# A change to a kernel

A Trainium2 kernel in raw Bass. Each change is traced through the code before it is run; then its result is given, and at the end why.

## The inputs

From the reference program:

~~~python
D_MODEL = 1024
BATCH = 1
SEQ = 1024
DEPTH = 1
DEC_BATCH = 8
DEC_SEQ = 8
PAST_LEN = 1024
PAGE_SIZE = 128
HEAD_DIM = 64
N_ATT_HEADS = 8
ATT_WIDTH = N_ATT_HEADS * HEAD_DIM
N_ML_HEADS = 8
ML_WIDTH = N_ML_HEADS * HEAD_DIM
DIL_GROUPS = ((128, 1), (512, 4), (2048, 16))
W_MAX = max(w for w, _ in DIL_GROUPS)
ML_CHUNK = 64
CONV_W = 4
N_MEM = 256
N_X_HEADS = 4
X_HEAD_DIM = D_MODEL // N_X_HEADS
D_FF = -(-8 * D_MODEL // (3 * 256)) * 256
RMS_EPS = 1e-6
NEG_INIT = -1e30
PROJ_SPLITS = (ATT_WIDTH, ATT_WIDTH, ATT_WIDTH, 2 * ML_WIDTH, ML_WIDTH, ML_WIDTH, N_ML_HEADS, N_ML_HEADS)
N_IN = sum(PROJ_SPLITS)
kernel_name = 'hybrid_dilated_attn_mlstm_decoder_step'
~~~

The reference program's inputs, by name, type and shape:

~~~text
x_prompt: float32 [1, 1024, 1024]
x_sample: float32 [8, 8, 1024]
mem_prompt: float32 [1, 256, 1024]
cache_win_k: float32 [8, 1024, 8, 64]
cache_win_v: float32 [8, 1024, 8, 64]
cache_mem_k: float32 [8, 256, 4, 256]
cache_mem_v: float32 [8, 256, 4, 256]
state_conv: float32 [8, 3, 1024]
state_mlstm_C: float32 [8, 8, 64, 64]
state_mlstm_n: float32 [8, 8, 64]
state_mlstm_m: float32 [8, 8]
g_mix: float32 [1024]
w_in: float32 [1024, 3600]
conv_w: float32 [4, 1024]
conv_b: float32 [1024]
b_ig: float32 [8]
b_fg: float32 [8]
b_og: float32 [512]
g_attn_out: float32 [512]
g_mlstm_out: float32 [512]
w_out: float32 [1024, 1024]
g_cross: float32 [1024]
g_mem: float32 [1024]
w_cq: float32 [1024, 1024]
w_ck: float32 [1024, 1024]
w_cv: float32 [1024, 1024]
w_co: float32 [1024, 1024]
g_ffn: float32 [1024]
w_gate: float32 [1024, 2816]
w_up: float32 [1024, 2816]
w_down: float32 [2816, 1024]
g_final: float32 [1024]
~~~

## The kernel

This version passes the check below. Parts that the changes do not touch are left out, as marked.

~~~python
from contextlib import ExitStack
import numpy as np
import concourse.bass as bass
from concourse import mybir
F32 = mybir.dt.float32
F32R = mybir.dt.float32r
ALU = mybir.AluOpType
ACT = mybir.ActivationFunctionType
AX_X = mybir.AxisListType.X
P = 128
D = 1024
KB = D // P
SEQ = 1024
DB, DT = 8, 8
NS = DB * DT
N = SEQ + NS
TT = 9
PAST = 1024
H, HD = 8, 64
NP = H // 2
AW = H * HD
NMEM, XH, XD = 256, 4, 256
# ... lines 23 to 27 left out
CHUNKS = ((0, 384), (384, 384), (768, 320))
NC = SEQ // P
G_MIX, G_CROSS, G_MEM, G_FFN, G_FINAL = 0, 8, 16, 24, 32
G_ATT, G_ML, CONV_W, CONV_B, B_OG, N_PAR = 40, 44, 48, 80, 88, 92
# ... lines 32 to 44 left out
    for pair in range(DB // 2):
# ... lines 46 to 68 left out
def build(nc, A, O):
    with ExitStack() as ctx:
        def sem(name):
            return ctx.enter_context(nc.semaphore(name))
        PS = ctx.enter_context(nc.psum_tensor("psum", [P, 8, 512], F32))
        BASE = 16512
        AT = {"ident": 0, "ones": 128, "params_T": 256, "eps": 352, "small": 360, "sample_q_wide": 512,
              "sample_k_new": 2560, "sample_v_new": 2816, "scratch": 3328, "weights": 7680, "x_hi": 13824, "x_lo": 22528,
              "wide": 31232, "end": 52992}
        def sb(name, *shape, at=None, dt=F32):
            at = AT[name] if at is None else at
            return nc.alloc_sbuf_tensor_at(name, list(shape), dt, offset=BASE + 4 * at)
        HB = sb("wide", P, AT["end"] - AT["wide"])
        XT0 = sb("residual_T_first", P, KB * N, at=AT["wide"])
        BIG = KB * N
        XTF = sb("residual_T", P, KB * N, at=AT["wide"] + BIG + 4352)
        XHI, XLO = (sb(n, P, KB * N, dt=F32R) for n in ("x_hi", "x_lo"))
        XN = sb("work_1", P, KB * N, at=AT["x_hi"])
        XW = sb("work_2", P, KB * N, at=AT["x_lo"])
        WRT = sb("weights_work", P, 6144, at=AT["weights"])
        RAW = sb("weights_raw", P, 2 * KB * P, at=AT["weights"])
        WHI = sb("weights_hi", P, 2 * KB * P, at=AT["weights"] + 2 * KB * P, dt=F32R)
        WLO = sb("weights_lo", P, 2 * KB * P, at=AT["weights"] + 4 * KB * P, dt=F32R)
        GHI = sb("hidden_hi", P, 6 * N, at=AT["wide"], dt=F32R)
        GLO = sb("hidden_lo", P, 6 * N, at=AT["wide"] + 6 * N, dt=F32R)
        SC = sb("scratch", P, 4352)
        IDENT = sb("ident", P, P)
        ONES = sb("ones", P, P)
        PAR = sb("params_T", P, N_PAR)
        EPSC = sb("eps", P, 1)
# ... lines 99 to 103 left out
        def cut(t, start, *shape):
            n = int(np.prod(shape))
            v = t[:, start:start + n]
            if len(shape) == 2:
                return v.rearrange("p (a b) -> p a b", b=shape[1])
            if len(shape) == 3:
                return v.rearrange("p (a b c) -> p a b c", b=shape[1], c=shape[2])
            return v
        XT = cut(XTF, 0, KB, N)
        x0 = cut(XT0, 0, KB, N)
        xn = cut(XN, 0, KB, N)
        xhi, xlo = cut(XHI, 0, KB, N), cut(XLO, 0, KB, N)
        cat = cut(HB, 0, KB, N)
        raw = cut(RAW, 0, 2, KB, P)
        whi, wlo = cut(WHI, 0, 2, KB, P), cut(WLO, 0, 2, KB, P)
        ghi, glo = cut(GHI, 0, 6, N), cut(GLO, 0, 6, N)
        nsq = cut(SC, 0, 2, N)
        nacc = cut(SC, 2 * N, N)
        nr = cut(SC, 3 * N, N)
        silu_g = cut(SC, 0, 2, N)
        phase_done = sem("phase_done")
        act_step, dve_step, pool_step = sem("act_step"), sem("dve_step"), sem("pool_step")
        w_landed = [sem(f"w_landed{i}") for i in range(2)]
        w_high, w_split = sem("w_high"), sem("w_split")
        n_high, n_half, n_low = sem("norm_high"), sem("norm_product"), sem("norm_low")
        z_ready, z_taken = sem("z_ready"), sem("z_taken")
        sq_ready, sq_summed, bcast_ready, rnorm_ready, norm_done = (
            sem("sq_ready"), sem("sq_summed"), sem("bcast_ready"), sem("rnorm_ready"),
            sem("norm_done"))
# ... lines 133 to 139 left out
        class Chain:
# ... lines 141 to 146 left out
            def meet(self):
                self.phase += 1
                self.eng.drain().then_inc(phase_done, 1)
# ... lines 150 to 196 stand in the diff
                for w, part in ((whi, 0), (whi, 1), (wlo, 0)):
                    for c, (t0, n) in enumerate(chunks):
# ... lines 199 to 205 stand in the diff
                    pe.wait_ge(z_taken, i * 2 + (n0 - ffn_blocks + s - 1))
                products(s, x, nk, chunks, before).then_inc(z_ready, 1)
# ... lines 208 to 230 stand in the diff
                nc.scalar.activation(nsq[:, (j0 + k) % 2, 0:cols], src[:, k, 0:cols], ACT.Square).then_inc(sq_ready, 1)
            act.wait_ge(bcast_ready, r0 + 1)
            chain = chains["act"]
            for c, (t0, w) in enumerate(CHUNKS):
                w = min(w, cols - t0)
                if w > 0:
                    last = nc.scalar.activation(nr[:, t0:t0 + w], PS[:, c, 0:w], ACT.Ln, bias=EPSC[:, 0:1],
                                                scale=1.0 / (nb * P))
            chain(last)
# ... lines 240 to 246 stand in the diff
                dve.wait_ge(sq_ready, j0 + k + 1)
                if k:
                    dve.wait_ge(sq_summed, j0 + k)
                    nc.vector.tensor_tensor(nacc[:, 0:cols], nacc[:, 0:cols], nsq[:, (j0 + k) % 2, 0:cols],
                                            ALU.add).then_inc(sq_summed, 1)
                else:
                    nc.vector.tensor_copy(nacc[:, 0:cols], nsq[:, (j0 + k) % 2, 0:cols]).then_inc(sq_summed, 1)
            meanwhile()
            dve.wait_ge(rnorm_ready, r0 + 1)
            def scaled(k, out):
                return nc.vector.scalar_tensor_tensor(out=out, in0=src[:, k, 0:cols], scalar=PAR[:, gain + k:gain + k + 1],
                                                      in1=nr[:, 0:cols], op0=ALU.mult, op1=ALU.mult)
            if not isinstance(dst, tuple):
                for k in range(nb):
                    last = scaled(k, dst[:, k, 0:cols])
                last.then_inc(norm_done, 1)
                return
            hi, lo = dst
            dve.wait_ge(sq_summed, j0 + nb)
            for k in range(nb + 1):
                if k < nb:
                    if k >= 2:
                        dve.wait_ge(n_low, s0 + k - 1)
                    scaled(k, nsq[:, k % 2, 0:cols]).then_inc(n_half, 1)
                if k:
                    dve.wait_ge(n_high, s0 + k)
                    nc.vector.tensor_tensor(lo[:, k - 1, 0:cols], nsq[:, (k - 1) % 2, 0:cols], hi[:, k - 1, 0:cols].bitcast(F32),
                                            ALU.subtract).then_inc(n_low, 1)
            dve.wait_ge(n_low, s0 + nb)
# ... lines 276 to 283 stand in the diff
                    mm = nc.tensor.matmul(PS[:, c, 0:w], ONES[:, :], nacc[:, t0:t0 + w], start=True, stop=True)
            mm.then_inc(bcast_ready, 1)
        def normed(pe, r0, s0):
            def before(k):
                if k == 0:
                    pe.wait_ge(rnorm_ready, r0 + 1)
                pe.wait_ge(n_low, s0 + k + 1)
            return before
# ... lines 292 to 334 left out
        aq, ak, av = (cut(HB, BIG + j * NP * N, NP, N) for j in range(3))
        akv = cut(HB, BIG + NP * N, 2 * NP, N)
        vtok = cut(HB, NP * N, TT - 1, AW)
        xt_stored, xt_back = sem("xt_stored"), sem("xt_back")
        AW0 = BIG + 2 * NP * N
# ... lines 340 to 346 stand in the diff
        k_stored = [sem(f"k_stored{i}") for i in range(4)]
        def kv_turn_tensor(pe):
            for g in range(2 * TT):
                t, which = g // 2, g % 2
# ... lines 351 to 356 left out
        def kv_turn_scalar(act):
            act.wait_ge(xt_stored, 16)
            for g in range(2 * TT):
                t, which = g // 2, g % 2
# ... lines 361 to 414 left out
        UNITS = [(h, qb) for h in range(H) for qb in range(NC)]
        GROUPS = [(u, g) for u, (h, qb) in enumerate(UNITS) for g in range((qb + 4) // 4)]
        after = {u: sum(1 for v, _ in GROUPS if v <= u) for u in range(len(UNITS))}
# ... lines 418 to 489 left out
            def take(u):
                h, qb = UNITS[u]
                for g in range((qb + 4) // 4):
                    n = after[u - 1] + g if u else g
                    w = min(4, qb + 1 - 4 * g) * P
                    act.wait_ge(pt_ready, n + 1)
                    if g == 0 and u >= 2:
                        act.wait_ge(o_ready, u - 1)
                    nc.scalar.activation(prob_T[u % 2][:, 512 * g:512 * g + w], PS[:, 4 + n % 2, 0:w], ACT.Copy).then_inc(pt_taken, 1)
# ... lines 499 to 521 left out
        qk = cut(HB, BIG, 2 * NP, N)
        mv = cut(HB, BIG + 2 * NP * N, NP, N)
        sig_o = cat[:, NP:2 * NP, :]
# ... lines 525 to 536 left out
        cols = cut(XN, ML0 + 2824, TT, 4, H)
        colx = cut(XN, ML0 + 3112, TT, 3, H)
        dec = cut(XN, ML0 + 3328, NP, NC + DB)
        bgate = cut(XN, ML0 + 3392, 2)
        mrow = cut(XN, ML0 + 3404, NC + DB)
        dkrow = cut(XN, ML0 + 3420, NC + DB)
# ... lines 543 to 554 stand in the diff
        conv_x = cut(XW, 0, KB, DB, 11)
        state_rows = cut(XW, 704, D)
# ... lines 557 to 565 left out
        def ml_tables(sp):
            sp.wait_ge(phase_done, 4 * PH["ml_proj"])
            with nc.allow_non_contiguous_dma(reason="small tables and columns"):
                for dst, src in ((head_sel.rearrange("p a b -> p (a b)"), A["head_sel"]),
                                 (pair_sel[0:H].rearrange("p a b -> p (a b)"), A["pair_sel"]),
# ... lines 571 to 577 stand in the diff
        gw_zeroed, gw_high, gw_split = sem("gw_zeroed"), sem("gw_high"), sem("gw_split")
        def gates_split(dve):
            dve.wait_ge(gw_landed, 32)
            nc.vector.tensor_copy(whi[:, 0], gate_w).then_inc(gw_high, 1)
            dve.wait_ge(gw_high, 1)
            nc.vector.tensor_tensor(wlo[:, 0], gate_w, whi[:, 0].bitcast(F32), ALU.subtract).then_inc(gw_split, 1)
        def gates_tensor(pe):
            pe.wait_ge(gw_split, 1)
            products(0, (xhi, xlo), KB, CHUNKS).then_inc(gate_ready, 1)
# ... lines 587 to 600 stand in the diff
            for g in range(TT + 5):
# ... lines 602 to 1217 left out
        mem_T = cut(HB, 2048, KB, NMEM)
        mvT = cut(HB, 4096, KB, NMEM)
# ... lines 1220 to 1230 stand in the diff
            for g in range(4):
                t, half = g // 2, g % 2
# ... lines 1233 to 1235 left out
        def mem_turn_vector(dve):
            for g in range(4):
# ... lines 1238 to 1243 stand in the diff
                for j in range(4):
                    mm = nc.tensor.transpose(PS[:, g, j * P:(j + 1) * P], src[:, 4 * half + j, t * P:(t + 1) * P], IDENT[:, :])
                mm.then_inc(mkv_turned, 1)
        def mkv_turn_scalar(act):
            for g in range(8):
                dst, t, half = (mk_tok, mv_tok)[g // 4], g % 4 // 2, g % 2
# ... lines 1250 to 1256 left out
        cq = cat
# ... lines 1258 to 1299 left out
            def high(t):
                act.wait_ge(xo_ready, t + 1)
                nc.scalar.activation(xhi[:, :, t * P:(t + 1) * P], PS[:, 6:8, :].rearrange("p a (j n) -> p (a j) n", j=4), ACT.Copy)\
                    .then_inc(xo_high, 1)
# ... lines 1304 to 1330 left out
            def low(t):
                dve.wait_ge(xo_high, t + 1)
                nc.vector.tensor_tensor(xlo[:, :, t * P:(t + 1) * P], out8, xhi[:, :, t * P:(t + 1) * P].bitcast(F32), ALU.subtract)\
                    .then_inc(xo_taken, 1)
# ... lines 1335 to 1435 left out
        def xsample_scalar(act):
# ... lines 1437 to 1446 left out
            for quad in range(2):
# ... lines 1448 to 1459 left out
                for k in range(KB):
                    out, src = sample_out(quad, k, xhi)
                    last = nc.scalar.activation(out, src, ACT.Copy)
                last.then_inc(yo_high, 1)
        def xsample_vector(dve):
            for quad in range(2):
# ... lines 1466 to 1471 left out
                nc.vector.tensor_scalar(yl[:, :], yl[:, :], xrec[:, 0:1], None, ALU.mult).then_inc(yn_ready, 1)
                dve.wait_ge(yo_high, quad + 1)
                for k in range(KB):
# ... lines 1475 to 1481 stand in the diff
                    pe.wait_ge(w_split, i * 2 + (n0 + s + 1))
                    if first:
# ... lines 1484 to 1534 stand in the diff
        def out_tensor(pe):
# ... lines 1536 to 1551 left out
        def out_store(sp):
# ... lines 1553 to 1558 left out
                    sp.dma_start(O["y_s"].rearrange("b t d -> (b t) d"), yst[0:NS, t % 4, :]).then_inc(y_stored[t % 4], 16)
# ... lines 1560 to 1567 stand in the diff
        count = 0
        for name, blocks in (("aq", 4), ("akv", 8), ("qk", 8), ("mv", 4), ("mo", 4), ("out", 8), ("mk", 8), ("mv2", 8), ("cq", 8),
                             ("co", 8), *((f"{x}{g}", 2 * n if x == "ffn" else KB) for g, n in enumerate(FGROUPS) for x in ("ffn", "down"))):
# ... lines 1571 to 1582 stand in the diff
            load_inputs(sp)
            win = A["w_in"]
# ... lines 1585 to 1605 left out
            sp.wait_ge(phase_done, 4 * PH["win"])
            sp.dma_start(XTF[:, :], XT_DRAM).then_inc(xt_back, 16)
            proj_load(sp, [w_view(A["w_out"])], 8, NB["out"])
# ... lines 1609 to 1616 stand in the diff
                proj_load(sp, [w_view(A[w], q0 * P) for w in ("w_gate", "w_up")], 2 * nb, NB[f"ffn{g}"])
                proj_load(sp, [w_view(A["w_down"], 0, q0 * P, nb)], KB, NB[f"down{g}"], nb)
# ... lines 1619 to 1621 left out
        @block.tensor
        def _(pe):
# ... lines 1624 to 1631 stand in the diff
            c.meet()
# ... lines 1633 to 1638 left out
            proj_tensor(pe, (xhi, xlo), 8, NB["qk"])
            proj_tensor(pe, (xhi, xlo), 4, NB["mv"])
            proj_tensor(pe, (xhi, xlo), 4, NB["mo"])
# ... lines 1642 to 1655 left out
            norm_tensor(pe, 4, N, *J["att"])
            norm_tensor(pe, 4, N, *J["ml"])
            proj_tensor(pe, (xhi, xlo), 8, NB["out"], before_first=normed(pe, J["ml"][1], J["att"][2]))
# ... lines 1659 to 1686 stand in the diff
        @block.scalar
# ... lines 1688 to 1705 stand in the diff
            c.meet()
# ... lines 1707 to 1712 left out
            chunk_scalar(act, [NC])
# ... lines 1714 to 1742 stand in the diff
        @block.vector
# ... lines 1744 to 1753 stand in the diff
            c.meet()
# ... lines 1755 to 1763 stand in the diff
            c.meet()
# ... lines 1765 to 1772 left out
            c.meet()
# ... lines 1774 to 1817 stand in the diff
                elif name == "conv_state":
# ... lines 1819 to 1856 left out
~~~

## The check

Each version is built for the chip and then run in the instruction-level simulator with its race detector on. The run must end, and the outputs must be finite and agree with the reference within bounds. A version can fail by a data race, a semaphore race, a deadlock, NaN or inf, wrong values, a read of memory that it has not written, or a refusal by the build. The simulator fills memory that was never written with NaN and refuses most reads of bytes that still belong to an earlier tile. The race detector takes semaphore waits and drains, with what follows from them, as order. Queue order serves between TensorE's matmuls and transposes, except in the row-tile case below; on another engine it does not order a compute instruction's write after an earlier compute instruction's read, whatever the distance. It also counts as data races, when nothing orders them, two engines on one PSUM bank and 32-partition quadrant, reads included; two matmuls from different row tiles of one tiling mode into one bank and quadrant; and two Pool instructions in which different Q7 cores both read or both write the same 16 partitions, the cores being counted from each operand's start partition. A wait on an engine's compute instruction covers its earlier compute instructions. Most reads of SBUF or PSUM bytes last written under another tensor's name are refused, padding included.

## Change 1, to the kernel above

~~~diff
--- before.py
+++ after.py
@@ -150,47 +150,48 @@
                 self.eng.wait_ge(phase_done, 4 * self.phase)
         def w_view(w, c0=0, r0=0, nk=KB):
             return w[r0:r0 + nk * P, :].rearrange("(k p) n -> p k n", p=P)[:, :, c0:]
-        def proj_load(sp, views, blocks, n0, nk=KB):
+        def proj_load(sp, views, blocks, n0, nk=KB, start=0):
             m = len(views)
-            def block(i, s):
-                c = i * 2 + s if m == 1 else i
-                sp.dma_start(raw[:, s, 0:nk], views[s % m][:, :, bass.ds(c * P, P)]).then_inc(w_landed[s], 16)
-            if n0 == 0:
-                block(0, 0)
-                block(0, 1)
-            with sp.Fori(1 if n0 == 0 else 0, blocks // 2) as i:
-                for s in range(2):
-                    sp.wait_ge(w_split, i * 2 + (n0 + s - 1))
-                    block(i, s)
-        def split_block(dve, i, s, n0, nk, first=False):
-            dve.wait_ge(w_landed[s], i * 16 + (16 * (n0 // 2) + 16))
-            if not first:
-                dve.wait_ge(z_ready, i * 2 + (n0 + s - 1))
-            nc.vector.tensor_copy(whi[:, s, 0:nk, :], raw[:, s, 0:nk, :]).then_inc(w_high, 1)
-            dve.wait_ge(w_high, i * 2 + (n0 + s + 1))
-            nc.vector.tensor_tensor(wlo[:, s, 0:nk, :], raw[:, s, 0:nk, :], whi[:, s, 0:nk, :].bitcast(F32), ALU.subtract)\
+            for j in range(start, blocks):
+                b = n0 + j
+                if b >= 2:
+                    sp.wait_ge(w_split, b - 1)
+                sp.dma_start(raw[:, b % 2, 0:nk], views[j % m][:, :, (j // m) * P:(j // m + 1) * P]).then_inc(w_landed[b % 2], 16)
+        def split_at(dve, b, nk=KB):
+            w = b % 2
+            dve.wait_ge(w_landed[w], 16 * (b // 2 + 1))
+            if b >= 2:
+                dve.wait_ge(z_ready, b - 1)
+            nc.vector.tensor_copy(whi[:, w, 0:nk, :], raw[:, w, 0:nk, :]).then_inc(w_high, 1)
+            dve.wait_ge(w_high, b + 1)
+            nc.vector.tensor_tensor(wlo[:, w, 0:nk, :], raw[:, w, 0:nk, :], whi[:, w, 0:nk, :].bitcast(F32), ALU.subtract)\
                 .then_inc(w_split, 1)
-        def split_first(dve, n0, nk=KB):
-            split_block(dve, 0, 0, n0, nk, n0 == 0)
-            split_block(dve, 0, 1, n0, nk, n0 == 0)
-        def proj_split(dve, blocks, n0, start=0):
-            with dve.Fori(start, blocks // 2) as i:
-                split_block(dve, i, 0, n0, KB)
-                split_block(dve, i, 1, n0, KB)
-        def proj_split_add(dve, dst, blocks, n0, nk=KB, split_next=lambda: None):
-            def add(i, s):
-                dve.wait_ge(z_ready, i * 2 + (n0 + s + 1))
+        def take(dve, dst, j, b, nr, scale, chunks):
+            dve.wait_ge(z_ready, b + 1)
+            for c, (t0, w) in enumerate(chunks):
+                out, src, r = dst[:, j, t0:t0 + w], PS[:, 3 * (b % 2) + c, 0:w], nr[:, t0:t0 + w]
+                if scale is None:
+                    last = nc.vector.tensor_tensor(out, src, r, ALU.mult)
+                else:
+                    last = nc.vector.scalar_tensor_tensor(out=out, in0=src, scalar=scale, in1=r, op0=ALU.mult, op1=ALU.mult)
+            last.then_inc(z_taken, 1)
+        def proj_split_take(dve, dst, blocks, n0, nr, ahead, scale=None, chunks=CHUNKS):
+            for j in range(blocks):
+                if j + 2 < blocks + ahead:
+                    split_at(dve, n0 + j + 2)
+                take(dve, dst, j, n0 + j, nr, scale, chunks)
+        def proj_split_add(dve, dst, blocks, n0, nk=KB, split_next=lambda s: None, after=lambda j: None):
+            for j in range(blocks):
+                if j + 2 < blocks:
+                    split_at(dve, n0 + j + 2, nk)
+                else:
+                    split_next(j + 2 - blocks)
+                dve.wait_ge(z_ready, n0 + j + 1)
                 for c, (t0, w) in enumerate(CHUNKS):
-                    out = dst[:, bass.ds(i * 2 + s, 1), t0:t0 + w]
-                    last = nc.vector.tensor_tensor(out, PS[:, 3 * s + c:3 * s + c + 1, 0:w], out, ALU.add)
+                    out = dst[:, j, t0:t0 + w]
+                    last = nc.vector.tensor_tensor(out, PS[:, 3 * ((n0 + j) % 2) + c, 0:w], out, ALU.add)
                 last.then_inc(z_taken, 1)
-            with dve.Fori(0, blocks // 2 - 1) as i:
-                for s in range(2):
-                    split_block(dve, i, s, n0 + 2, nk)
-                    add(i, s)
-            split_next()
-            add(blocks // 2 - 1, 0)
-            add(blocks // 2 - 1, 1)
+                after(j)
         def products(s, x, nk, chunks, before=lambda k: None):
             for k in range(nk):
                 before(k)
@@ -199,7 +200,7 @@
                         mm = nc.tensor.matmul(PS[:, 3 * s + c, 0:n], w[:, s, k], x[part][:, k, t0:t0 + n],
                                               start=(k == 0 and w is whi and part == 0), stop=(k == nk - 1 and w is wlo))
             return mm
-        def proj_tensor(pe, x, blocks, n0, chunks=CHUNKS, nk=KB, ffn_blocks=0, before_first=None):
+        def proj_tensor(pe, x, blocks, n0, chunks=CHUNKS, nk=KB, ffn_blocks=0, before_first=None, before_second=lambda k: None):
             def block(i, s, first, before=lambda k: None):
                 pe.wait_ge(w_split, i * 2 + (n0 + s + 1))
                 if not first:
@@ -208,23 +209,59 @@
             peel = n0 == 0 or before_first is not None
             if peel:
                 block(0, 0, n0 == 0, before_first or (lambda k: None))
-                block(0, 1, n0 == 0)
+                block(0, 1, n0 == 0, before_second)
             with pe.Fori(1 if peel else 0, blocks // 2) as i:
                 block(i, 0, False)
                 block(i, 1, False)
-        def evac_block(act, dst, i, s, n0, scale=1.0, chunks=CHUNKS):
-            act.wait_ge(z_ready, i * 2 + (n0 + s + 1))
-            for c, (t0, w) in enumerate(chunks):
-                last = nc.scalar.activation(dst[:, bass.ds(i * 2 + s, 1), t0:t0 + w], PS[:, 3 * s + c:3 * s + c + 1, 0:w],
-                                            ACT.Copy, scale=scale)
-            last.then_inc(z_taken, 1)
-        def proj_evac(act, dst, blocks, n0, scale=1.0, chunks=CHUNKS):
-            with act.Fori(0, blocks // 2) as i:
-                evac_block(act, dst, i, 0, n0, scale, chunks)
-                evac_block(act, dst, i, 1, n0, scale, chunks)
-        def norm_scalar(act, src, hi, nb, cols, j0, r0, s0):
-            if r0:
-                act.wait_ge(norm_done, r0)
+        def square(act, src, k, cols, j0):
+            if j0 + k >= 2:
+                act.wait_ge(sq_summed, j0 + k - 1)
+            nc.scalar.activation(nsq[:, (j0 + k) % 2, 0:cols], src[:, k, 0:cols], ACT.Square).then_inc(sq_ready, 1)
+        def add_square(dve, acc, k, cols, j0):
+            dve.wait_ge(sq_ready, j0 + k + 1)
+            if k:
+                dve.wait_ge(sq_summed, j0 + k)
+                nc.vector.tensor_tensor(acc[:, 0:cols], acc[:, 0:cols], nsq[:, (j0 + k) % 2, 0:cols], ALU.add).then_inc(sq_summed, 1)
+            else:
+                nc.vector.tensor_copy(acc[:, 0:cols], nsq[:, (j0 + k) % 2, 0:cols]).then_inc(sq_summed, 1)
+        def high(src, hi, k, cols, gain):
+            nc.scalar.activation(hi[:, k, 0:cols], src[:, k, 0:cols], ACT.Copy, scale=PAR[:, gain + k:gain + k + 1]).then_inc(n_high, 1)
+        def low(dve, src, hi, lo, k, cols, gain, s0):
+            dve.wait_ge(n_high, s0 + k + 1)
+            nc.vector.scalar_tensor_tensor(out=lo[:, k, 0:cols], in0=src[:, k, 0:cols], scalar=PAR[:, gain + k:gain + k + 1],
+                                           in1=hi[:, k, 0:cols].bitcast(F32), op0=ALU.mult, op1=ALU.subtract).then_inc(n_low, 1)
+        HALF = SEQ // 2
+        sums_taken, tail_ready = sem("sums_taken"), sem("sums_tail_ready")
+        def sums_tensor(pe, acc, summed, sums):
+            pe.wait_ge(summed, sums)
+            for h in range(2):
+                mm = nc.tensor.matmul(PS[:, 6 + h, :], ONES[:, :], acc[:, h * HALF:(h + 1) * HALF], start=True, stop=True)
+            mm.then_inc(bcast_ready, 1)
+        def sums_tail_tensor(pe, acc, n):
+            pe.wait_ge(sums_taken, n + 1)
+            nc.tensor.matmul(PS[:, 6, 0:NS], ONES[:, :], acc[:, SEQ:N], start=True, stop=True).then_inc(tail_ready, 1)
+        def rnorm_scalar(act, r0, n):
+            act.wait_ge(bcast_ready, r0 + 1)
+            for h in range(2):
+                last = nc.scalar.activation(nr[:, h * HALF:(h + 1) * HALF], PS[:, 6 + h, :], ACT.Ln, bias=EPSC[:, 0:1], scale=1.0 / D)
+            last.then_inc(sums_taken, 1)
+            act.wait_ge(tail_ready, n + 1)
+            chains["act"](nc.scalar.activation(nr[:, SEQ:N], PS[:, 6, 0:NS], ACT.Ln, bias=EPSC[:, 0:1], scale=1.0 / D))
+            nc.scalar.activation(nr[:, :], nr[:, :], ACT.Exp, scale=-0.5).then_inc(rnorm_ready, 1)
+        def sums_hooks(pe, acc, summed, sums, n, first, tail, s0=None):
+            def before(k):
+                if s0 is not None:
+                    pe.wait_ge(n_low, s0 + k + 1)
+                if k == first:
+                    sums_tensor(pe, acc, summed, sums)
+                if k == tail:
+                    sums_tail_tensor(pe, acc, n)
+            return before
+        def lows(pe, s0):
+            return lambda k: pe.wait_ge(n_low, s0 + k + 1)
+        def norm_scalar(act, src, hi, nb, cols, j0, r0, s0, h0, done):
+            if done:
+                act.wait_ge(norm_done, done)
             for k in range(nb):
                 if j0 + k >= 2:
                     act.wait_ge(sq_summed, j0 + k - 1)
@@ -240,7 +277,7 @@
             nc.scalar.activation(nr[:, 0:cols], nr[:, 0:cols], ACT.Exp, scale=-0.5).then_inc(rnorm_ready, 1)
             if hi is not None:
                 for k in range(nb):
-                    act.wait_ge(n_half, s0 + k + 1)
+                    act.wait_ge(n_half, h0 + k + 1)
                     nc.scalar.activation(hi[:, k, 0:cols], nsq[:, k % 2, 0:cols], ACT.Copy).then_inc(n_high, 1)
         def norm_vector(dve, src, dst, nb, cols, gain, j0, r0, s0, meanwhile=lambda: None):
             for k in range(nb):
@@ -276,8 +313,7 @@
             nc.vector.memset(SMALL[:, 41:42], 0.0).then_inc(norm_done, 1)
         def norm_tensor(pe, nb, cols, j0, r0, s0):
             pe.wait_ge(sq_summed, j0 + nb)
-            if r0:
-                pe.wait_ge(rnorm_ready, r0)
+            pe.wait_ge(rnorm_ready, r0)
             for c, (t0, w) in enumerate(CHUNKS):
                 w = min(w, cols - t0)
                 if w > 0:
@@ -340,7 +376,7 @@
         att_tok = cut(HB, AW0, NC, AW)
         bias_tab = cut(WRT, 4096, 2, SEQ)
         logit = cut(SC, 0, 3, SEQ)
-        prob_T = cut(SC, 3 * SEQ, SEQ), cut(WRT, 2048, SEQ)
+        prob_T = cut(HB, 2 * SEQ, SEQ), cut(WRT, 2048, SEQ)
         k_stage = cut(WRT, 0, 4, AW)
         q_pad = cut(HB, 0, 2, SEQ)
         kv_turned, kv_taken, q_padded = sem("kv_turned"), sem("kv_taken"), sem("q_padded")
@@ -543,12 +579,12 @@
         m_out = cut(XN, ML0 + 3436, DB + 1)
         ktok = cut(XW, 0, TT, AW)
         gate_w = cut(SC, 0, KB, P)
-        g_raw = [cut(SC, (1 + j) * N, N) for j in range(2)]
+        g_raw = cut(SC, N, N)
         gb, gm, gw = (cut(SC, j * N, N) for j in range(3))
         gu = cut(XW, TT * AW, N)
         rows4 = cut(WRT, 0, N)
         gi, gf = cut(WRT, N, N), cut(WRT, 2 * N, N)
-        conv_acc = cut(SC, 0, N), cut(SC, 3 * N, N)
+        conv_acc = cut(SC, 0, N), cut(SC, 2 * N, N)
         conv_tail = SMALL[:, 72:96].rearrange("p (k j) -> p k j", k=KB)
         conv_s = cut(XW, 1728, KB, DB, DT)
         tail_stage = cut(WRT, 3 * N, D)
@@ -571,7 +607,7 @@
                                  (causal, A["causal"]), (sample_causal[0:NS], A["sample_causal"]),
                                  (restart[0:H], A["restart"]), (batch_sel[0:NS], A["batch_sel"]),
                                  (bgate[0:H, 0:1], A["b_ig"].rearrange("(a b) -> a b", b=1)),
-                                 (bgate[0:H, 1:2], A["b_fg"].rearrange("(a b) -> a b", b=1)),
+                                 (bgate[32:32 + H, 0:1], A["b_fg"].rearrange("(a b) -> a b", b=1)),
                                  (mrow[0:H, NC:NC + DB], A["state_mlstm_m"].rearrange("b h -> h b")),
                                  (state_rows[0:DB * 3], A["state_conv"].rearrange("b j c -> (b j) c"))):
                     sp.dma_start(dst, src).then_inc(ml_landed, 16)
@@ -587,14 +623,14 @@
         def gates_vector(dve):
             dve.wait_ge(gate_ready, 1)
             for c, (t0, w) in enumerate(CHUNKS):
-                nc.vector.tensor_copy(g_raw[0][0:H, t0:t0 + w], PS[0:H, c, 0:w])
-                last = nc.vector.tensor_copy(g_raw[1][0:H, t0:t0 + w], PS[32:32 + H, c, 0:w])
+                for r in (slice(0, H), slice(32, 32 + H)):
+                    last = nc.vector.tensor_tensor(g_raw[r, t0:t0 + w], PS[r, c, 0:w], nr[r, t0:t0 + w], ALU.mult)
             last.then_inc(gates_read, 1)
         gates_read = sem("gates_read")
         def gate_bias_vector(dve):
             dve.wait_ge(ml_landed, 160)
-            for j, g in enumerate((gi, gf)):
-                nc.vector.tensor_scalar(g[0:H], g_raw[j][0:H], bgate[0:H, j:j + 1], None, ALU.add)
+            for g, r in (gi, slice(0, H)), (gf, slice(32, 32 + H)):
+                nc.vector.tensor_scalar(g[0:H], g_raw[r], bgate[r, 0:1], None, ALU.add)
         ct_turned, ct_taken = sem("ct_turned"), sem("ct_taken")
         def conv_state_tensor(pe):
             pe.wait_ge(ml_landed, 160)
@@ -1220,11 +1256,13 @@
         mk_tok = cut(sb("mem_k_tok", P, 2 * D, at=AT["sample_q_wide"]), 0, 2, D)
         mkT = cut(HB, BIG, KB, NMEM)
         mv_tok = cut(HB, BIG + 2048, 2, D)
-        mhi, mlo = cut(XHI, 0, KB, NMEM), cut(XLO, 0, KB, NMEM)
+        mhi = cut(sb("mem_hi", P, KB * NMEM, at=AT["wide"] + 6144, dt=F32R), 0, KB, NMEM)
+        mlo = cut(sb("mem_lo", P, KB * NMEM, at=AT["wide"], dt=F32R), 0, KB, NMEM)
+        macc, mnr = cut(SC, 512, NMEM), cut(SC, N + 512, NMEM)
         mem_landed, mem_turned, mkv_turned, mkv_taken = (
             sem(n) for n in ("mem_landed", "mem_turned", "mkv_turned", "mkv_taken"))
         def mem_load(sp):
-            sp.wait_ge(norm_done, J["ml"][1] + 1)
+            sp.wait_ge(norm_done, 2)
             sp.dma_start(mem_tok[:, :, :], A["mem_prompt"][0].rearrange("(t p) d -> p t d", p=P)).then_inc(mem_landed, 16)
         def mem_turn_tensor(pe):
             pe.wait_ge(mem_landed, 16)
@@ -1238,6 +1276,13 @@
                 t, half = g // 2, g % 2
                 dve.wait_ge(mem_turned, g + 1)
                 nc.vector.tensor_copy(mem_T[:, 4 * half:4 * half + 4, t * P:(t + 1) * P], PS[:, g, :].rearrange("p (j n) -> p j n", j=4))
+        def mem_sums_tensor(pe):
+            pe.wait_ge(sq_summed, J["mem"][0] + KB)
+            nc.tensor.matmul(PS[:, 6, 0:NMEM], ONES[:, :], macc, start=True, stop=True).then_inc(bcast_ready, 1)
+        def mem_rnorm_scalar(act):
+            act.wait_ge(bcast_ready, J["mem"][1] + 1)
+            chains["act"](nc.scalar.activation(mnr, PS[:, 6, 0:NMEM], ACT.Ln, bias=EPSC[:, 0:1], scale=1.0 / D))
+            nc.scalar.activation(mnr, mnr, ACT.Exp, scale=-0.5).then_inc(rnorm_ready, 1)
         def mkv_turn_tensor(pe):
             for g in range(8):
                 src, t, half = (mkT, mvT)[g // 4], g % 4 // 2, g % 2
@@ -1475,7 +1520,9 @@
                     (hi, src), (lo, _) = sample_out(quad, k, xhi), sample_out(quad, k, xlo)
                     last = nc.vector.tensor_tensor(lo, src, hi.bitcast(F32), ALU.subtract)
                 last.then_inc(yo_taken, 1)
-        gate_taken, up_taken, h_high, h_low = sem("gate_taken"), sem("up_taken"), sem("hidden_high"), sem("hidden_low")
+        gate_taken, up_taken, silu_done, prod_ready, h_high, h_low = (
+            sem("gate_taken"), sem("up_taken"), sem("silu_done"), sem("prod_ready"), sem("hidden_high"), sem("hidden_low"))
+        up_r = cut(SC, 2 * N, N)
         def ffn_tensor(pe, nb, n0, q0, others, before_first=lambda k: None):
             def pair(i, first, before=lambda k: None):
                 for s in range(2):
@@ -1484,51 +1531,43 @@
                         pe.wait_ge(z_taken, others + s - 1)
                     else:
                         pe.wait_ge((gate_taken, up_taken)[s], i + q0)
-                    products(s, (xhi, xlo), KB, CHUNKS, before).then_inc(z_ready, 1)
+                    products(s, (xhi, xlo), KB, CHUNKS, (lambda k: None) if s else before).then_inc(z_ready, 1)
             pair(0, True, before_first)
             with pe.Fori(1, nb) as i:
                 pair(i, False)
         def down_tensor(pe, nb, n0, q0):
             pe.wait_ge(gate_taken, q0 + nb)
             proj_tensor(pe, (ghi, glo), KB, n0, nk=nb, ffn_blocks=2 * (q0 + nb), before_first=lambda k: pe.wait_ge(h_low, q0 + k + 1))
-        def ffn_scalar(act, nb, n0, q0):
-            def pair(i, s, first):
-                act.wait_ge(z_ready, i * 4 + (n0 + 2 * s + 1))
-                if not first:
-                    act.wait_ge(h_low, i * 2 + (q0 + s - 1))
+        def ffn_scalar(act, nb, q0):
+            for i in range(nb):
+                q = q0 + i
+                act.wait_ge(gate_taken, q + 1)
+                nc.scalar.activation(silu_g[:, q % 2], silu_g[:, q % 2], ACT.Silu).then_inc(silu_done, 1)
+                act.wait_ge(prod_ready, q + 1)
+                nc.scalar.activation(ghi[:, i], silu_g[:, q % 2], ACT.Copy).then_inc(h_high, 1)
+        def ffn_vector(dve, nb, n0, q0):
+            for i in range(nb):
+                q, gate, up = q0 + i, n0 + 2 * i, n0 + 2 * i + 1
+                nk = KB if i + 1 < nb else nb
+                split_at(dve, gate + 2, nk)
+                dve.wait_ge(z_ready, gate + 1)
+                if q >= 2:
+                    dve.wait_ge(h_low, q - 1)
                 for c, (t0, w) in enumerate(CHUNKS):
-                    last = nc.scalar.activation(silu_g[:, s, t0:t0 + w], PS[:, c, 0:w], ACT.Silu)
+                    last = nc.vector.tensor_tensor(silu_g[:, q % 2, t0:t0 + w], PS[:, c, 0:w], nr[:, t0:t0 + w], ALU.mult)
                 last.then_inc(gate_taken, 1)
-                act.wait_ge(up_taken, i * 2 + (q0 + s + 1))
-                nc.scalar.activation(ghi[:, bass.ds(i * 2 + s, 1), :], silu_g[:, s:s + 1, :], ACT.Copy).then_inc(h_high, 1)
-            if q0 == 0:
-                pair(0, 0, True)
-                pair(0, 1, True)
-            with act.Fori(1 if q0 == 0 else 0, nb // 2) as i:
-                pair(i, 0, False)
-                pair(i, 1, False)
-        def ffn_vector(dve, nb, n0, q0):
-            def split_pair(i, s):
-                for which in range(2):
-                    split_block(dve, i * 2, which, n0 + 2 * s, KB)
-            def combine(i, s):
-                dve.wait_ge(z_ready, i * 4 + (n0 + 2 * s + 2))
-                dve.wait_ge(gate_taken, i * 2 + (q0 + s + 1))
+                split_at(dve, up + 2, nk)
+                dve.wait_ge(z_ready, up + 1)
+                if q >= 1:
+                    dve.wait_ge(prod_ready, q)
                 for c, (t0, w) in enumerate(CHUNKS):
-                    last = nc.vector.tensor_tensor(silu_g[:, s, t0:t0 + w], PS[:, 3 + c, 0:w], silu_g[:, s, t0:t0 + w], ALU.mult)
+                    last = nc.vector.tensor_tensor(up_r[:, t0:t0 + w], PS[:, 3 + c, 0:w], nr[:, t0:t0 + w], ALU.mult)
                 last.then_inc(up_taken, 1)
-                dve.wait_ge(h_high, i * 2 + (q0 + s + 1))
-                nc.vector.tensor_tensor(glo[:, bass.ds(i * 2 + s, 1), :], silu_g[:, s:s + 1, :],
-                                        ghi[:, bass.ds(i * 2 + s, 1), :].bitcast(F32), ALU.subtract).then_inc(h_low, 1)
-            with dve.Fori(0, nb // 2 - 1) as i:
-                split_pair(i, 1)
-                combine(i, 0)
-                split_pair(i + 1, 0)
-                combine(i, 1)
-            split_pair(nb // 2 - 1, 1)
-            combine(nb // 2 - 1, 0)
-            split_first(dve, n0 + 2 * nb, nb)
-            combine(nb // 2 - 1, 1)
+                dve.wait_ge(up_taken, q + 1)
+                dve.wait_ge(silu_done, q + 1)
+                nc.vector.tensor_tensor(silu_g[:, q % 2], silu_g[:, q % 2], up_r, ALU.mult).then_inc(prod_ready, 1)
+                dve.wait_ge(h_high, q + 1)
+                nc.vector.tensor_tensor(glo[:, i], silu_g[:, q % 2], ghi[:, i].bitcast(F32), ALU.subtract).then_inc(h_low, 1)
         yst = cut(HB, 0, 4, D)
         y_turned, y_taken = sem("y_turned"), sem("y_taken")
         y_stored = [sem(f"y_stored{i}") for i in range(4)]
@@ -1560,8 +1599,8 @@
             for s in range(4):
                 sp.wait_ge(y_stored[s], 16 * len(range(s, TT, 4)))
         order = ["turn", "att_proj", "kv", "att", "ml_proj", "conv_state", "conv", "gates", "chunks", "sample",
-                 "win", "out", "mem_turn", "mem_proj", "mkv", "cq", "cross", "xsample", "co",
-                 "ffn_down", "final_norm", "end"]
+                 "win", "out", "mem_turn", "mem_proj", "mkv", "cq", "cross", "xsample",
+                 "final_norm", "end"]
         PH = {name: i + 1 for i, name in enumerate(order)}
         groups = [(n, sum(FGROUPS[:g])) for g, n in enumerate(FGROUPS)]
         NB = {}
@@ -1571,12 +1610,31 @@
             NB[name] = count
             count += blocks
         MCH = ((0, NMEM),)
-        J = {}
-        j = 0
-        for r, (name, nb) in enumerate((("x", 8), ("att", 4), ("ml", 4), ("mem", 8), ("cross", 8), ("ffn", 8), ("final", 8))):
-            J[name] = (j, r, j)
-            j += nb
+        J = {"x": (0, 0, 0), "att": (0, 1, 8), "ml": (4, 2, 12), "cross": (8, 4, 24), "mem": (16, 3, 16), "ffn": (24, 5, 32),
+             "final": (32, 6, 40)}
         chains = {}
+        px, px_square = cut(HB, BIG, N), cut(HB, BIG + N, N)
+        px_ready, x_squared, x_summed = sem("pool_squares"), sem("x_squared"), sem("x_summed")
+        def x_squares_pool(pool):
+            chain = chains["pool"]
+            chain(nc.gpsimd.tensor_tensor(px, x0[:, 4], x0[:, 4], ALU.mult))
+            for k in range(5, KB):
+                chain(nc.gpsimd.tensor_tensor(px_square, x0[:, k], x0[:, k], ALU.mult))
+                last = nc.gpsimd.tensor_tensor(px, px, px_square, ALU.add)
+                if k + 1 < KB:
+                    chain(last)
+            last.then_inc(px_ready, 1)
+        def x_sum_vector(dve):
+            for k in range(4):
+                dve.wait_ge(x_squared, k + 1)
+                if k:
+                    dve.wait_ge(x_summed, k)
+                    nc.vector.tensor_tensor(nacc, nacc, nsq[:, k % 2], ALU.add).then_inc(x_summed, 1)
+                else:
+                    nc.vector.tensor_copy(nacc, nsq[:, 0]).then_inc(x_summed, 1)
+            dve.wait_ge(px_ready, 1)
+            dve.wait_ge(x_summed, 4)
+            nc.vector.tensor_tensor(nacc, nacc, px, ALU.add).then_inc(x_summed, 1)
         block = ctx.enter_context(nc.Block())
         @block.sync
         def _(sp):
@@ -1609,8 +1667,9 @@
             mem_load(sp)
             proj_load(sp, [w_view(A["w_ck"])], 8, NB["mk"])
             proj_load(sp, [w_view(A["w_cv"])], 8, NB["mv2"])
+            proj_load(sp, [w_view(A["w_cq"])], 2, NB["cq"])
             mkv_store(sp)
-            proj_load(sp, [w_view(A["w_cq"])], 8, NB["cq"])
+            proj_load(sp, [w_view(A["w_cq"])], 8, NB["cq"], start=2)
             xsample_load(sp)
             proj_load(sp, [w_view(A["w_co"])], 8, NB["co"])
             for g, (nb, q0) in enumerate(groups):
@@ -1624,8 +1683,7 @@
             c = chains["pe"] = Chain(pe, None)
             turn_tensor(pe)
             c.meet()
-            norm_tensor(pe, KB, N, *J["x"])
-            proj_tensor(pe, (xhi, xlo), 4, NB["aq"], before_first=normed(pe, *J["x"][1:]))
+            proj_tensor(pe, (xhi, xlo), 4, NB["aq"], before_first=lows(pe, J["x"][2]), before_second=sums_hooks(pe, nacc, x_summed, 5, 0, 3, 5))
             proj_tensor(pe, (xhi, xlo), 8, NB["akv"])
             c.meet()
             kv_turn_tensor(pe)
@@ -1659,28 +1717,25 @@
             c.meet()
             mem_turn_tensor(pe)
             c.meet()
-            norm_tensor(pe, KB, NMEM, *J["mem"])
-            proj_tensor(pe, (mhi, mlo), 8, NB["mk"], MCH, before_first=normed(pe, *J["mem"][1:]))
+            proj_tensor(pe, (mhi, mlo), 8, NB["mk"], MCH, before_first=lows(pe, J["mem"][2]),
+                        before_second=lambda k: mem_sums_tensor(pe) if k == 6 else None)
             proj_tensor(pe, (mhi, mlo), 8, NB["mv2"], MCH)
             c.meet()
             mkv_turn_tensor(pe)
             c.meet()
-            norm_tensor(pe, KB, N, *J["cross"])
-            proj_tensor(pe, (xhi, xlo), 8, NB["cq"], before_first=normed(pe, *J["cross"][1:]))
+            proj_tensor(pe, (xhi, xlo), 8, NB["cq"], before_first=sums_hooks(pe, nacc, sq_summed, J["cross"][0] + KB, 1, 0, 2, J["cross"][2]))
             c.meet()
             cross_tensor(pe)
             c.meet()
             xsample_tensor(pe)
             c.meet()
             proj_tensor(pe, (xhi, xlo), 8, NB["co"])
-            c.meet()
-            norm_tensor(pe, KB, N, *J["ffn"])
+            ffn_first = sums_hooks(pe, nacc, sq_summed, J["ffn"][0] + KB, 2, 3, 5, J["ffn"][2])
             for g, (nb, q0) in enumerate(groups):
-                ffn_tensor(pe, nb, NB[f"ffn{g}"], q0, NB["ffn0"] + g * KB,
-                           (lambda k: None) if g else normed(pe, *J["ffn"][1:]))
+                ffn_tensor(pe, nb, NB[f"ffn{g}"], q0, NB["ffn0"] + g * KB, (lambda k: None) if g else ffn_first)
                 down_tensor(pe, nb, NB[f"down{g}"], q0)
-            c.meet()
-            norm_tensor(pe, KB, N, *J["final"])
+            sums_tensor(pe, nacc, sq_summed, J["final"][0] + KB)
+            sums_tail_tensor(pe, nacc, 3)
             c.meet()
             out_tensor(pe)
             c.meet()
@@ -1688,18 +1743,20 @@
         def _(act):
             c = chains["act"] = Chain(act, act_step)
             c.meet()
-            norm_scalar(act, x0, xhi, KB, N, *J["x"])
-            proj_evac(act, aq, 4, NB["aq"], HD ** -0.5)
-            proj_evac(act, akv, 8, NB["akv"])
+            for k in range(KB):
+                high(x0, xhi, k, N, G_MIX)
+            for k in range(4):
+                if k >= 2:
+                    act.wait_ge(x_summed, k - 1)
+                nc.scalar.activation(nsq[:, k % 2], x0[:, k], ACT.Square).then_inc(x_squared, 1)
+            rnorm_scalar(act, J["x"][1], 0)
             c.meet()
             kv_turn_scalar(act)
             c.meet()
             att_scalar(act)
             att_turn_scalar(act)
             c.meet()
-            proj_evac(act, qk, 8, NB["qk"])
             for j in range(2 * NP):
-                evac_block(act, (mv, sig_o)[j // NP], j % NP // 2, j % 2, NB[("mv", "mo")[j // NP]])
                 conv_silu(act, j)
             c.meet()
             conv_state_scalar(act)
@@ -1714,29 +1771,44 @@
             c.meet()
             win_scalar(act)
             c.meet()
-            norm_scalar(act, cat, xhi, 4, N, *J["att"])
-            norm_scalar(act, cat[:, NP:, :], xhi[:, NP:, :], 4, N, *J["ml"])
-            c.meet()
-            c.meet()
-            norm_scalar(act, mem_T, mhi, KB, NMEM, *J["mem"])
-            proj_evac(act, mkT, 8, NB["mk"], chunks=MCH)
-            proj_evac(act, mvT, 8, NB["mv2"], chunks=MCH)
+            norm_scalar(act, cat, xhi, 4, N, *J["att"], 0, 0)
+            norm_scalar(act, cat[:, NP:, :], xhi[:, NP:, :], 4, N, *J["ml"], 4, 1)
+            for k in range(KB):
+                act.wait_ge(z_taken, NB["out"] + k + 1)
+                square(act, XT, k, N, J["cross"][0])
+            c.meet()
+            c.meet()
+            for k in range(KB):
+                high(mem_T, mhi, k, NMEM, G_MEM)
+            for k in range(KB):
+                square(act, mem_T, k, NMEM, J["mem"][0])
+            mem_rnorm_scalar(act)
+            for k in range(KB):
+                high(XT, xhi, k, N, G_CROSS)
             c.meet()
             mkv_turn_scalar(act)
             c.meet()
-            norm_scalar(act, XT, xhi, KB, N, *J["cross"])
-            proj_evac(act, cq, 8, NB["cq"], XD ** -0.5)
+            rnorm_scalar(act, J["cross"][1], 1)
             c.meet()
             cross_scalar(act)
             c.meet()
             xsample_scalar(act)
             c.meet()
-            c.meet()
-            norm_scalar(act, XT, xhi, KB, N, *J["ffn"])
+            for k in range(KB):
+                act.wait_ge(z_taken, NB["co"] + k + 1)
+                if k + 1 < KB:
+                    square(act, XT, k, N, J["ffn"][0])
+            high(XT, xhi, 0, N, G_FFN)
+            square(act, XT, KB - 1, N, J["ffn"][0])
+            for k in range(1, KB):
+                high(XT, xhi, k, N, G_FFN)
+            rnorm_scalar(act, J["ffn"][1], 2)
             for g, (nb, q0) in enumerate(groups):
-                ffn_scalar(act, nb, NB[f"ffn{g}"], q0)
-            c.meet()
-            norm_scalar(act, XT, None, KB, N, *J["final"])
+                ffn_scalar(act, nb, q0)
+            for k in range(KB):
+                act.wait_ge(z_taken, NB["ffn0"] + KB * (len(groups) - 1) + k + 1)
+                square(act, XT, k, N, J["final"][0])
+            rnorm_scalar(act, J["final"][1], 3)
             c.meet()
             out_scalar(act)
             c.meet()
@@ -1744,10 +1816,15 @@
         def _(dve):
             c = chains["dve"] = Chain(dve, dve_step)
             turn_vector(dve)
-            c.meet()
-            norm_vector(dve, x0, (xhi, xlo), KB, N, G_MIX, *J["x"], lambda: split_first(dve, NB["aq"]))
-            proj_split(dve, 4, NB["aq"], 1)
-            proj_split(dve, 8, NB["akv"])
+            split_at(dve, NB["aq"])
+            c.meet()
+            for k in range(KB):
+                low(dve, x0, xhi, xlo, k, N, G_MIX, J["x"][2])
+            split_at(dve, NB["aq"] + 1)
+            x_sum_vector(dve)
+            dve.wait_ge(rnorm_ready, J["x"][1] + 1)
+            proj_split_take(dve, aq, 4, NB["aq"], nr, 2, HD ** -0.5)
+            proj_split_take(dve, akv, 8, NB["akv"], nr, 0)
             c.meet()
             c.meet()
             att_vector(dve)
@@ -1755,9 +1832,13 @@
             nc.vector.memset(gate_w[:, :, :], 0.0).then_inc(gw_zeroed, 1)
             gates_split(dve)
             gates_vector(dve)
-            proj_split(dve, 8, NB["qk"])
+            split_at(dve, NB["qk"])
+            split_at(dve, NB["qk"] + 1)
+            proj_split_take(dve, qk, 8, NB["qk"], nr, 2)
             for j in range(2 * NP):
-                split_block(dve, j // 2, j % 2, NB["mv"], KB)
+                if j + 2 < 2 * NP:
+                    split_at(dve, NB["mv"] + j + 2)
+                take(dve, (mv, sig_o)[j // NP], j % NP, NB["mv"] + j, nr, None, CHUNKS)
                 conv_block(dve, j)
             c.meet()
             gate_bias_vector(dve)
@@ -1774,44 +1855,73 @@
             win_vector(dve)
             c.meet()
             norm_vector(dve, cat, (xhi, xlo), 4, N, G_ATT, *J["att"])
-            norm_vector(dve, cat[:, NP:, :], (xhi[:, NP:, :], xlo[:, NP:, :]), 4, N, G_ML, *J["ml"],
-                        lambda: split_first(dve, NB["out"]))
+            def split_out():
+                split_at(dve, NB["out"])
+                split_at(dve, NB["out"] + 1)
+            norm_vector(dve, cat[:, NP:, :], (xhi[:, NP:, :], xlo[:, NP:, :]), 4, N, G_ML, *J["ml"], split_out)
             dve.wait_ge(xt_back, 16)
-            proj_split_add(dve, XT, 8, NB["out"])
+            def sum_cross(j):
+                if j:
+                    add_square(dve, nacc, j - 1, N, J["cross"][0])
+            proj_split_add(dve, XT, 8, NB["out"], KB, lambda s: split_at(dve, NB["mk"] + s), sum_cross)
+            add_square(dve, nacc, KB - 1, N, J["cross"][0])
             c.meet()
             mem_turn_vector(dve)
             c.meet()
-            norm_vector(dve, mem_T, (mhi, mlo), KB, NMEM, G_MEM, *J["mem"], lambda: split_first(dve, NB["mk"]))
-            proj_split(dve, 8, NB["mk"], 1)
-            proj_split(dve, 8, NB["mv2"])
-            c.meet()
-            c.meet()
-            norm_vector(dve, XT, (xhi, xlo), KB, N, G_CROSS, *J["cross"], lambda: split_first(dve, NB["cq"]))
-            proj_split(dve, 8, NB["cq"], 1)
+            for k in range(KB):
+                low(dve, mem_T, mhi, mlo, k, NMEM, G_MEM, J["mem"][2])
+            for k in range(KB):
+                add_square(dve, macc, k, NMEM, J["mem"][0])
+            dve.wait_ge(rnorm_ready, J["mem"][1] + 1)
+            for j in range(2 * KB):
+                split_at(dve, NB["mk"] + j + 2)
+                take(dve, (mkT, mvT)[j // KB], j % KB, NB["mk"] + j, mnr, None, MCH)
+                if j % 2:
+                    low(dve, XT, xhi, xlo, j // 2, N, G_CROSS, J["cross"][2])
+            c.meet()
+            c.meet()
+            dve.wait_ge(rnorm_ready, J["cross"][1] + 1)
+            proj_split_take(dve, cq, 8, NB["cq"], nr, 0, XD ** -0.5)
             c.meet()
             cross_vector(dve)
             c.meet()
             xsample_vector(dve)
             c.meet()
-            split_first(dve, NB["co"])
-            proj_split_add(dve, XT, 8, NB["co"])
-            c.meet()
-            norm_vector(dve, XT, (xhi, xlo), KB, N, G_FFN, *J["ffn"], lambda: split_first(dve, NB["ffn0"]))
+            split_at(dve, NB["co"])
+            split_at(dve, NB["co"] + 1)
+            def sum_ffn(j):
+                if j:
+                    add_square(dve, nacc, j - 1, N, J["ffn"][0])
+            proj_split_add(dve, XT, 8, NB["co"], KB, lambda s: split_at(dve, NB["ffn0"] + s), sum_ffn)
+            low(dve, XT, xhi, xlo, 0, N, G_FFN, J["ffn"][2])
+            low(dve, XT, xhi, xlo, 1, N, G_FFN, J["ffn"][2])
+            add_square(dve, nacc, KB - 1, N, J["ffn"][0])
+            for k in range(2, KB):
+                low(dve, XT, xhi, xlo, k, N, G_FFN, J["ffn"][2])
+            dve.wait_ge(rnorm_ready, J["ffn"][1] + 1)
+            def sum_final(j):
+                if j:
+                    add_square(dve, nacc, j - 1, N, J["final"][0])
             for g, (nb, q0) in enumerate(groups):
                 ffn_vector(dve, nb, NB[f"ffn{g}"], q0)
-                def split_next():
-                    if g + 1 < len(groups):
-                        split_first(dve, NB[f"ffn{g + 1}"])
-                proj_split_add(dve, XT, KB, NB[f"down{g}"], nb, split_next)
-            c.meet()
-            norm_vector(dve, XT, xn, KB, N, G_FINAL, *J["final"])
+                if g + 1 < len(groups):
+                    proj_split_add(dve, XT, KB, NB[f"down{g}"], nb, lambda s: split_at(dve, NB[f"ffn{g + 1}"] + s))
+                else:
+                    proj_split_add(dve, XT, KB, NB[f"down{g}"], nb, after=sum_final)
+            add_square(dve, nacc, KB - 1, N, J["final"][0])
+            dve.wait_ge(rnorm_ready, J["final"][1] + 1)
+            for k in range(KB):
+                nc.vector.scalar_tensor_tensor(out=xn[:, k], in0=XT[:, k], scalar=PAR[:, G_FINAL + k:G_FINAL + k + 1],
+                                               in1=nr, op0=ALU.mult, op1=ALU.mult)
             c.meet()
             c.meet()
         @block.gpsimd
         def _(pool):
             c = chains["pool"] = Chain(pool, pool_step)
             for name in order:
-                if name == "kv":
+                if name == "att_proj":
+                    x_squares_pool(pool)
+                elif name == "kv":
                     q_wide_pool(pool)
                 elif name == "att":
                     att_pool(pool)
~~~

### Trace

1. Diff in order.
- `proj_load` becomes an unrolled loop with `start`. `split_at`, `take`, `proj_split_take` and a new `proj_split_add` replace the split and evacuation loops: WRT slots b%2, banks 3*(b%2)+c, `w_landed`, `w_high`, `w_split`, `z_ready`, `z_taken`.
- `before_second` is added. New `square`, `add_square`, `high`, `low`, the sums functions (banks 6, 7) and `rnorm_scalar`.
- `norm_scalar` gets h0 and done; `norm_tensor` waits r0 always.
- `prob_T[0]` moves to HB 2048. `g_raw` is one buffer, `conv_acc[1]` goes to SC 2N, `bgate` uses rows 32..39.
- `mhi`, `mlo`, `macc`, `mnr` are new places; `mem_load` waits 2.
- The FFN is rewritten with `up_r`, `silu_done`, `prod_ready`.
- `order` loses "co" and "ffn_down"; J is rewritten; Pool takes x squares; the engine bodies follow.

2. Weight pipeline. b=0: load unguarded, wait `w_landed[0]`>=16, `w_high`>=1, `w_split`=1. b=2: SP waits `w_split`>=1, DVE waits `w_landed[0]`>=32 and `z_ready`>=1, so block 0's matmuls are finished before whi slot 0 is replaced. b=35 (last of out): `z_ready`>=34. The NB bases are aq 0, akv 4, qk 12, mv 20, mo 24, out 28, mk 36, mv2 44, cq 52, co 60, ffn0 68, all even, so PE's s equals b%2.

3. Are blocks split once each? aq with ahead 2 splits 2..5; akv with ahead 0 splits 6..11. qk: 12, 13 explicitly, then 14..21; the mv/mo loop splits 22..27. out: 28, 29, then 30..35, then mk 36, 37. The memory loop splits 38..53, which includes cq 0 and 1. Their loads stand before `mkv_store(sp)` as `proj_load(..., 2, NB["cq"])`, and `start=2` resumes. No gap and no duplicate.

4. Start of the kernel. DVE's `split_at(dve, NB["aq"])` runs before the first meet and needs a landed block 0. The SP lines after `win = A["w_in"]` and the turn's staging buffers are left out; nothing printed makes SP wait for that phase. This point stays unseen.

5. x phase. Pool writes px (HB 8704..9791) and px_square (9792..10879), chained, after the turn meet; x0 ends at 8704. DVE waits `px_ready`>=1 and `x_summed`>=4. PE's second block waits `x_summed`>=5 at k=3, writes banks 6 and 7; ACT reads, increments `sums_taken`; PE at k=5 writes bank 6 again only after `sums_taken`>=1. Does aq[0] overwrite px too soon? DVE waits `rnorm_ready`>=1, which follows `x_summed` 5, so that read is finished. Inside `rnorm_scalar` the chain after the tail Ln covers the earlier Ln writes before Exp.

6. A cycle there? ACT: eight highs, then squares needing `x_summed` 1 and 2. DVE: eight lows, split block 1, sums. PE block 0 needs only lows and `w_split` 1. The chain moves forward. Afterwards split 2 needs `z_ready` 1, and PE block 2 needs `z_taken` 1 from the first take.

7. nr must live through attention until the gates. It lies at SC 3264..4351. logit ends at 3072; the old prob_T[0] (3072..4095) would have hit it and has moved. The new one is HB 2048..3071, between q_pad (0..2047) and vtok (from 4352). ACT waited `xt_stored` in kv before writing over x0. If attention's turned output lands in cat over it, the PE transposes follow the PE reads in queue order. The rest of attention's use of SC is left out.

8. Gates. PSUM rows 32..39 times nr rows 32..39 go to g_raw rows 32..39, with one PSUM input per operation. The bias DMA now fills `bgate[32:32 + H, 0:1]`, and `bgate[r, 0:1]` reads it, under the same tensor; `ml_landed` still counts ten. g_raw (1088..2175) is clear of gate_w (0..1023), conv_acc (0..1087 and 2176..3263) and nr.
PE's bank 0 rewrite for block 12 waits `w_split` 13, which DVE reaches after its gate reads.

9. J counts. sq: att 0, ml 4, cross 8, mem 16, ffn 24, final 32; execution is in that order with 4, 4, then eights. n_high/n_low: x 0, att 8, ml 12, mem 16, cross 24, ffn 32. r: x 0, att 1, ml 2, mem 3, cross 4, ffn 5, final 6; the memory's broadcast does come before cross's. n_half has only att and ml: h0 0 and 4. `norm_done` reaches 1 and 2, so `mem_load`'s 2 is met after both.

10. Memory phase. mlo HB 0..2047, mem_T 2048..4095, mvT 4096..6143, mhi 6144..8191, mkT from 8704, XT from 13056: disjoint. mem_tok's place is left out, but its PE reads end before the meet. nsq slots use 0..255 and 1088..1343; macc 512..767 and mnr 1600..1855 are outside them, and nacc (2176..3263) keeps the cross sum. mhi and mlo are written under mem_hi and mem_lo and read under the same names. PE's k==6 hook waits `sq_summed`>=24, which DVE reaches without waiting for PE. ACT's cross highs write xhi, which PE does not read in this phase.

11. Cross. The hook's first=0 waits `sq_summed`>=16; tail=2 waits `sums_taken`>=2. ACT enters with `bcast_ready`>=5. Mem adds nothing to `sums_taken`, so the counts hold.

12. co to ffn without a meet. ACT waits `z_taken` up to 68 before high(0), so PE has finished reading xhi for co. DVE's low(0) comes after `z_ready` 68. At j=7 DVE adds square 6, ready after `z_taken` 67. ACT's square 7 waits `sq_summed`>=30, met by six adds. PE's first gate block waits `z_taken` 67 for banks 0..2, and the first up block waits 68 for 3..5.

13. FFN. q=0: up_r shares bytes with nacc; PE's last nacc read precedes `rnorm_ready` 6. q=2: slot 0 is rewritten after `h_low`>=1, and `h_high` 1 was waited by DVE earlier. up_r at q waits `prod_ready`>=q. The product waits `up_taken` and `silu_done`; ACT's copy waits `prod_ready`. The last pair splits down blocks with nk=nb, matching the load. `down_tensor` waits `gate_taken`, and `h_low` covers up's bank reads. ghi and glo end at 13056, where XT begins. For group 1, ACT's ghi write follows DVE's waits on every down block.

14. Final. ACT waits `z_taken` 68+8(G-1)+k+1; the preceding DVE read of silu_g is covered. nacc's first copy follows `h_high`, which follows `prod_ready`, so the old up_r read is ordered. nr is rewritten after the FFN multiplies. The xn write over xhi follows PE's finished products.

15. Meets. PE, ACT and DVE each lose exactly the two meets for the removed names; Pool and PH come from `order`. ACT keeps out, mem_turn, then the memory work.

16. Arithmetic. hi plus lo represents gain*x, and r is a factor per token applied on the output columns, which are tokens. Gates, values and both FFN halves all receive r. The score scales are retained as the float `scalar`.

17. Forecast. No fault follows from the printed lines. The riskiest new access is up_r over nacc, closed by `dve.wait_ge(rnorm_ready, J["ffn"][1] + 1)`. The remaining doubt is the unseen staging around the early split and the unseen attention scratch. A pass is expected.

Verdict before the run: it passes the check (chance of passing: 79 in 100).

### Result

The version passed the check. It also gave the right result on a Trainium2 chip.

## Why change 1 passed

A near version deadlocked:

~~~text
DeadlockException: Deadlock detected!
simulate(): machine quiescent with 6 timeline(s) still parked — deadlock:
  Core 0: DVE waits for ACT, ACT waits for DVE.
  The program has branches, so an instruction said to be still to come may never run.
  Core 0: DVE is stuck at I-12645 (TensorCopy, kernel.py:226): sq_ready (Sem113) is 32 and must be >= 33. ACT I-9336 (Activation, kernel.py:219) would add 1, but comes 1 instruction after I-9335, where ACT is stuck; 7 more instructions would add to it.
[cut]
~~~

From that version to this one:

~~~diff
--- before.py
+++ after.py
@@ -1807,5 +1807,5 @@
                 ffn_scalar(act, nb, q0)
             for k in range(KB):
-                act.wait_ge(z_taken, NB[f"down{len(groups) - 1}"] + k + 1)
+                act.wait_ge(z_taken, NB["ffn0"] + KB * (len(groups) - 1) + k + 1)
                 square(act, XT, k, N, J["final"][0])
             rnorm_scalar(act, J["final"][1], 3)
~~~

The easiest place to break is the last group's `down` blocks, where ACT squares `XT` while DVE still adds into it. ACT's wait must count `z_taken` as it is really incremented. FFN blocks take numbers in `NB` and raise `z_ready`, but their evacuations increment `gate_taken` and `up_taken`, never `z_taken`. `z_taken` is therefore 68 = `NB["ffn0"]` after `co`, and each group's `down` adds `KB` = 8. The passing wait, `NB["ffn0"] + KB * (len(groups) - 1) + k + 1`, is met as soon as DVE has added column block k.

The near version waited on `NB[f"down{len(groups) - 1}"] + k + 1`, which also counts every gate and up block. `z_taken` cannot reach that.

The message fits. At j=1 `sum_final` calls `add_square` for k=0 with j0=32, so DVE needs `sq_ready` >= 33 and finds 32. ACT is stuck at I-9335, one instruction before the Activation that would add 1, and seven more squares follow. The message does not print ACT's semaphore; that it is `z_taken` follows from the differing line. The rule comes from the code: a wait must be reachable by increments that do not themselves need the waiter's instructions after that wait. DVE adds square j-1 only after incrementing `z_taken` for block j, so the passing order moves forward.

The trace in hindsight. The forecast was right. Step 14 decided it: it gave ACT's wait as "68+8(G-1)+k+1", the true `z_taken` count, though in one short clause that never says FFN blocks leave `z_taken` alone. Step 12's 67 and 68 rest on the same base. Step 4 rested on left-out SP lines and step 7 partly on unseen attention scratch; the pass settles both for the checker, and the separate chip run gave the right result.

To carry over. When a wait on a shared counter is written from a block-numbering table, recount which blocks really increment that semaphore; blocks evacuated through other semaphores, as the FFN ones here, make the table's base too high and the wait unreachable.
